# A change to a kernel

A Trainium2 kernel in Tile for eight cores. Each change is traced through the code before it is run; then its result is given, and at the end why.

## The inputs

From the reference program:

~~~python
D_MODEL = 1024
BATCH = 1
SEQ = 1024
DEPTH = 2
GRID_W = 64
CTX_LEN = 256
N_MIXERS = 2
MIXER_ATTN = 0
MIXER_POOL = 1
N_HEADS = 8
HEAD_DIM = 64
V_DIM = 2 * HEAD_DIM
QK_WIDTH = N_HEADS * 2 * HEAD_DIM
V_WIDTH = N_HEADS * V_DIM
ROPE_BASE = 10000.0
ROPE_PAIRS_PER_AXIS = HEAD_DIM // 4
POOL_WINDOWS = (2, 4, 8, 16)
N_POOL_GROUPS = len(POOL_WINDOWS)
POOL_GROUP = D_MODEL // N_POOL_GROUPS
D_FF = -(-8 * D_MODEL // (3 * 256)) * 256
Q_BLOCK = 128
ALPHA = (2.0 * DEPTH) ** 0.25
BETA = (8.0 * DEPTH) ** -0.25
LN_EPS = 1e-5
N_MOD = 6
N_ATTN_LAYERS = (DEPTH + 1) // 2
N_POOL_LAYERS = DEPTH // 2
kernel_name = "hybrid_diffattn_pool_dit_backbone"
_drawn_inputs = setup_float32
def setup_float32(seed: int = 0) -> dict:
    key = jax.random.key(0)
    ks = jax.random.split(key, 16)
    D = D_MODEL
    f32 = jnp.float32
    return {
        "x": jax.random.normal(ks[0], (BATCH, SEQ, D), f32),
        "c": jax.random.normal(ks[1], (BATCH, D), f32),
        "ctx": jax.random.normal(ks[2], (BATCH, CTX_LEN, D), f32),
        "c_ctx": jax.random.normal(ks[3], (D,), f32),
        "w_mod": jax.random.normal(ks[4], (DEPTH, D, N_MOD * D), f32) * (0.5 * D ** -0.5),
        "b_mod": jax.random.normal(ks[5], (DEPTH, N_MOD * D), f32) * 0.01,
        "ln_g": 1.0 + 0.02 * jax.random.normal(ks[6], (DEPTH, 2, D), f32),
        "ln_b": 0.02 * jax.random.normal(ks[7], (DEPTH, 2, D), f32),
        "attn_w_qkv": jax.random.normal(ks[8], (N_ATTN_LAYERS, D, QK_WIDTH + QK_WIDTH + V_WIDTH), f32) * D ** -0.5,
        "attn_lambda": 0.1 * jax.random.normal(ks[9], (N_ATTN_LAYERS, 4, HEAD_DIM), f32),
        "attn_subln_g": 1.0 + 0.02 * jax.random.normal(ks[10], (N_ATTN_LAYERS, V_DIM), f32),
        "attn_w_o": jax.random.normal(ks[11], (N_ATTN_LAYERS, V_WIDTH, D), f32) * (V_WIDTH ** -0.5 * BETA),
        "pool_w": jax.random.normal(ks[12], (N_POOL_LAYERS, N_POOL_GROUPS, POOL_GROUP, POOL_GROUP), f32) * (POOL_GROUP ** -0.5 * BETA),
        "pool_scale": 0.5 + 0.05 * jax.random.normal(ks[13], (N_POOL_LAYERS, D), f32),
        "ffn_w_in": jax.random.normal(ks[14], (DEPTH, D, 2 * D_FF), f32) * D ** -0.5,
        "ffn_w_out": jax.random.normal(ks[15], (DEPTH, D_FF, D), f32) * (D_FF ** -0.5 * BETA),
    }
def setup_float32(seed=0):
    import zlib
    import numpy as np
    out = dict(_drawn_inputs(seed))
    spreads = {}
    factors = {'ctx': 5.329, 'b_mod': 8.0, 'attn_lambda': 8.0, 'attn_subln_g': 33.722, 'pool_scale': 8.0}
    for name, (base, spread) in spreads.items():
        noise = np.random.default_rng([zlib.crc32(name.encode()), seed]).standard_normal(out[name].shape)
        drawn = base * np.exp(spread * noise) if base else spread * noise
        out[name] = __import__('jax').numpy.asarray(drawn.astype(out[name].dtype))
    for name, factor in factors.items():
        out[name] = (out[name] * factor).astype(out[name].dtype)
    return out
def setup_inputs():
    return {k: jnp.asarray(v).astype(jnp.bfloat16) for k, v in setup_float32(0).items()}
~~~

## The kernel

This version passes the check below.

~~~python
import math
import ml_dtypes
import numpy as np
import concourse.bass as bass
from concourse import mybir
BF = mybir.dt.bfloat16
F32 = mybir.dt.float32
I32 = mybir.dt.int32
ACT = mybir.ActivationFunctionType
ALU = mybir.AluOpType
AX = mybir.AxisListType
GROUPS = [list(range(8))]
ALPHA = math.sqrt(2.0)
EPS = 1e-5
FSH = 352
FT = (0, 128, 224)
NT = (5, 3)
def input_shard_spec():
    ax = ("core_a", "core_b", "hbm")
    return {"w_mod": (None, ax, None), "c": (None, ax), "c_ctx": (ax,)}
def _bf(a):
    return np.ascontiguousarray(a).astype(ml_dtypes.bfloat16)
def _tables():
    t = {}
    t["ident"] = _bf(np.eye(128))
    pos = np.arange(1024)
    inv = np.power(10000.0, -np.arange(16, dtype=np.float64) / 16)
    ang = np.concatenate([(pos // 64)[:, None] * inv, (pos % 64)[:, None] * inv], axis=-1)
    ang = ang.reshape(8, 8, 16, 32).transpose(1, 0, 2, 3).reshape(1024, 32).T
    t["cos"] = _bf(np.tile(np.cos(ang), (4, 1)))
    t["sin"] = _bf(np.tile(np.sin(ang), (4, 1)))
    perm = np.zeros((128, 128))
    for base in (0, 64):
        for i in range(32):
            perm[base + 32 + i, base + i] = -1.0
            perm[base + i, base + 32 + i] = 1.0
    t["perm"] = _bf(perm)
    m = np.zeros((128, 5, 80))
    for b in range(5):
        for r in range(8):
            for a in range(16):
                m[r * 16 + a, b, b * 16 + a] = 1.0
    t["rsum"] = _bf(m.reshape(128, 400))
    gs = np.zeros((64, 8, 128))
    for r in range(8):
        for j in range(8):
            gs[r * 8 + j, j, :] = 1.0
    t["gsel"] = _bf(gs.reshape(64, 1024))
    full = np.zeros((4, 1024, 1024))
    for w, win in enumerate((2, 4, 8, 16)):
        for s in range(1024):
            lo, hi = max(s - win // 2, 0), min(s + win - win // 2, 1024)
            full[w, lo:hi, s] = 1.0 / (hi - lo)
            full[w, s, s] -= 1.0
    d1rows = list(range(72, 128)) + list(range(8))
    tab = np.zeros((8, 128, 4, 4, 64))
    for r in range(8):
        cols = full[:, :, [r * 128 + q for q in d1rows]]
        tab[r, 0:80, 0] = cols[:, r * 128:r * 128 + 80].transpose(1, 0, 2)
        tab[r, 0:48, 1] = cols[:, r * 128 + 80:r * 128 + 128].transpose(1, 0, 2)
        for o in range(8):
            if o != r:
                tab[r, o * 8:o * 8 + 8, 2] = cols[:, o * 128:o * 128 + 8].transpose(1, 0, 2)
                tab[r, o * 8:o * 8 + 8, 3] = cols[:, o * 128 + 120:o * 128 + 128].transpose(1, 0, 2)
    t["pd1"] = _bf(tab.reshape(8, 128, 1024))
    p0 = full[:, 128:208, 128 + 8:128 + 72].transpose(1, 0, 2)
    sel = np.zeros((80, 2, 64))
    for j, q in enumerate(d1rows):
        if q < 80:
            sel[q, 0, j] = 1.0
        else:
            sel[q - 80, 1, j] = 1.0
    t["pd0"] = _bf(np.concatenate([p0.reshape(80, 256), sel.reshape(80, 128)], axis=1))
    return t
def kernel(tc, ins, outs):
    nc = tc.nc
    T = {k: nc.inline_tensor(v, name="tbl_" + k) for k, v in _tables().items()}
    T = {k: v[:] for k, v in T.items()}
    ins = {k: v[:] for k, v in ins.items()}
    pid = nc.sync.partition_id()
    sy = nc.sync
    SYNC = mybir.DependencyInfo(mybir.DependencyClass.Sync, mybir.DependencyReason.DATA)
    chain = []
    def ld(out, in_):
        d = sy.dma_start(out=out, in_=in_)
        if len(chain) >= 4:
            tc.add_manual_dep(d.ins, chain[-4].ins.name, SYNC, reason="queue depth")
        chain.append(d)
    def lds(out, in_):
        sy.dma_start(out=out, in_=in_)
    def bcast(vec, n):
        return vec.unsqueeze(0).broadcast_to((128, n))
    with tc.sbuf_pool(name="cst", bufs=1) as P, tc.psum_pool(name="ps", bufs=1) as PS:
        def ps1(tag, shape, dt=F32, name="ps"):
            return PS.tile(shape, dt, name=name + tag, tag=tag, bufs=2)
        def ps2(shape, dt=F32, name="psz"):
            return PS.tile(shape, dt, name=name, tag="z", bufs=2)
        def zpair(name):
            return [ps2([128, 512], name=name) for _ in range(2)]
        win, wout = [], []
        def loadw(L, pool):
            wi = pool.tile([128, 2, 8, FSH], BF, name=f"win{L}")
            src = ins["ffn_w_in"][L].rearrange("(k p) c -> p k c", p=128)
            for i in range(2):
                for k in range(2):
                    ld(wi[:, i, 4 * k:4 * k + 4, :], src[:, 4 * k:4 * k + 4, bass.ds(pid * FSH + i * 2816, FSH)])
            w2 = pool.tile([128, 3, 1024], BF, name=f"wout{L}")
            nc.gpsimd.memset(w2[0:32, 2, :], 0.0)
            for i in range(2):
                ld(w2[:, i, :], ins["ffn_w_out"][L, bass.ds(pid * FSH + i * 128, 128), :])
            ld(w2[32:128, 2, :], ins["ffn_w_out"][L, bass.ds(pid * FSH + 256, 96), :])
            win.append(wi)
            wout.append(w2)
        E_ctx = tc.sbuf_pool(name="early", bufs=1)
        E = E_ctx.__enter__()
        wma = E.tile([128, 2048], BF, name="wma")
        cc2 = P.tile([128, 2], BF, name="cc2")
        nc.scalar.dma_start(out=cc2[:, 0:1], in_=ins["c"].rearrange("o d -> d o"))
        nc.scalar.dma_start(out=cc2[:, 1:2], in_=ins["c_ctx"].unsqueeze(1))
        ident = P.tile([128, 128], BF, name="ident")
        nc.scalar.dma_start(out=ident[:], in_=T["ident"][:, :])
        for i in range(2):
            ld(wma[:, i * 1024:(i + 1) * 1024], ins["w_mod"][0, :, i * 1024:(i + 1) * 1024])
        mhalf = P.tile([128, 1], F32, name="mhalf")
        nc.vector.memset(mhalf[:], -0.5)
        rowsa = E.tile([128, 128], BF, name="rowsa")
        nc.vector.memset(rowsa[:], 0.0)
        rowsb = E.tile([128, 128], BF, name="rowsb")
        nc.vector.memset(rowsb[:], 0.0)
        lds(rowsa[0:96, :], ins["b_mod"].rearrange("l (a b) -> (l a) b", b=128))
        wqkv = E.tile([128, 3, 8, 128], BF, name="wqkv")
        wq_src = ins["attn_w_qkv"][0].rearrange("(k p) c -> p k c", p=128)
        def ldqkv(i):
            for k in range(2):
                ld(wqkv[:, i, 4 * k:4 * k + 4, :], wq_src[:, 4 * k:4 * k + 4, bass.ds(pid * 128 + i * 1024, 128)])
        xs = E.tile([128, 8, 1024], BF, name="xs")
        xv = ins["x"].rearrange("o (j p) d -> p (o j) d", p=128)
        for q in range(8):
            ld(xs[:, q, :], xv[:, q, :])
        ldqkv(1)
        perm = E.tile([128, 128], BF, name="perm")
        lds(perm[:], T["perm"][:, :])
        ldqkv(0)
        cos = E.tile([128, 1024], BF, name="cos")
        ld(cos[:], T["cos"][:, :])
        sin = E.tile([128, 1024], BF, name="sin")
        ld(sin[:], T["sin"][:, :])
        cs = E.tile([128, 2, 1024], BF, name="cs")
        for q in range(2):
            ld(cs[:, q, :], ins["ctx"].rearrange("o (j p) d -> p (o j) d", p=128)[:, q, :])
        ldqkv(2)
        lds(rowsb[0:32, :], ins["ln_g"].rearrange("l j (a b) -> (l j a) b", b=128))
        lds(rowsb[32:64, :], ins["ln_b"].rearrange("l j (a b) -> (l j a) b", b=128))
        lds(rowsb[64:65, :], ins["attn_subln_g"])
        lamv = E.tile([128, 256], BF, name="lamv")
        lds(lamv[:], bcast(ins["attn_lambda"].flatten(), 256))
        gbias = E.tile([8, 512], BF, name="gbias")
        for i in range(4):
            o_ = 2048 + 3072 * (i % 2)
            lds(gbias[2 * i:2 * i + 2, :], ins["b_mod"][i // 2, o_:o_ + 1024].rearrange("(a b) -> a b", b=512))
        gsel = P.tile([64, 8, 128], BF, name="gsel")
        lds(gsel[:], T["gsel"].rearrange("p (j q) -> p j q", j=8))
        wmg = E.tile([128, 4, 1024], BF, name="wmg")
        for i in range(4):
            ld(wmg[:, i, :], ins["w_mod"][i // 2, :, 2048 + 3072 * (i % 2):3072 + 3072 * (i % 2)])
        wo = P.tile([128, 8, 1024], BF, name="wo")
        for h in range(4):
            ld(wo[:, h, :], ins["attn_w_o"][0].rearrange("(h e) d -> e h d", e=128)[:, h, :])
        wmb = E.tile([128, 5, 1024], BF, name="wmb")
        for i in range(5):
            L_, o_ = ((0, 3072), (0, 4096), (1, 1024), (1, 3072), (1, 4096))[i]
            ld(wmb[:, i, :], ins["w_mod"][L_, :, o_:o_ + 1024])
        for h in range(4, 8):
            ld(wo[:, h, :], ins["attn_w_o"][0].rearrange("(h e) d -> e h d", e=128)[:, h, :])
        xown = [P.tile([80, 1024], BF, name="xown0"), P.tile([48, 1024], BF, name="xown1")]
        ld(xown[0][:], ins["x"][0, bass.ds(pid * 128, 80), :])
        ld(xown[1][:], ins["x"][0, bass.ds(pid * 128 + 80, 48), :])
        loadw(0, P)
        def exchange(dst, src, **kw):
            with tc.collective(replica_groups=GROUPS, shared_outs=[dst], sems=1) as cc:
                (recv,) = cc.sems
                n = cc.remote_dma_broadcast_einops(dst, src, remote_sem=recv, **kw)
                cc.wait_inc(recv, n, acquire=[dst])
        scv = P.tile([128, 2], BF, name="scv")
        silu = nc.scalar.activation(scv[:], cc2[:], ACT.Silu)
        pm = ps1("S", [128, 32], name="pm")
        for j in range(16):
            nc.tensor.matmul(pm[:, 2 * j:2 * j + 2], wma[:, j * 128:(j + 1) * 128], scv[:], start=True, stop=True)
        mpart = E.tile([128, 32], F32, name="mpart")
        nc.vector.tensor_copy(mpart[:], pm[:])
        mall = E.tile([128, 8, 32], F32, name="mall")
        exchange(mall[:], mpart[:], repeat="R p c -> S p R c")
        pre = nc.scalar.preload_act_table_set("natural_log_exp_and_others")
        tc.add_manual_dep(pre.ins, silu.ins.name, mybir.DependencyInfo(mybir.DependencyClass.NoSync, mybir.DependencyReason.DATA), reason="table order")
        cola = P.tile([128, 96], F32, name="cola")
        colp0 = ps1("S", [128, 128], BF, name="colp0")
        nc.tensor.transpose(colp0[:], rowsa[:], ident[:])
        nc.vector.tensor_copy(cola[:], colp0[:, 0:96])
        cols0 = P.tile([128, 16], F32, name="cols0")
        nc.vector.tensor_copy(cols0[:, 0:8], cola[:, 0:8])
        nc.vector.tensor_scalar(cols0[:, 8:16], cola[:, 8:16], 1.0, None, op0=ALU.add)
        mod1 = P.tile([128, 16, 2], F32, name="mod1")
        nc.vector.tensor_reduce(out=mod1[:].rearrange("p a b -> p (a b)"), in_=mall[:].rearrange("p r c -> p c r"), axis=AX.X, op=ALU.add)
        nc.vector.tensor_tensor(mod1[:], mod1[:], cols0[:].unsqueeze(2).broadcast_to((128, 16, 2)), op=ALU.add)
        xT = E.tile([128, 8, 1024], BF, name="xT")
        cT = E.tile([128, 8, 256], BF, name="cT")
        bk = [ps2([128, 1024], BF, name="xz")[:] for _ in range(2)] + [ps1(tg, [128, 1024], BF, name="xb")[:] for tg in ("st", "st", "m", "m", "S", "S")]
        for j in range(8):
            for k in range(8):
                nc.tensor.transpose(bk[k][:, j * 128:(j + 1) * 128], xs[:, j, k * 128:(k + 1) * 128], ident[:])
        def modulate(o, i, k, v):
            if k % 2 == 0:
                nc.scalar.activation(o, i, ACT.Identity, bias=mod1[:, k, v:v + 1], scale=mod1[:, 8 + k, v:v + 1])
            else:
                nc.vector.tensor_scalar(o, i, mod1[:, 8 + k, v:v + 1], mod1[:, k, v:v + 1], op0=ALU.mult, op1=ALU.add)
        for k in range(8):
            modulate(xT[:, k, :].rearrange("p (t j a) -> p j t a", t=8, j=8), bk[k].rearrange("p (j t a) -> p j t a", j=8, t=8), k, 0)
        qA = P.tile([128, 1024], BF, name="qA")
        qB = P.tile([128, 1024], BF, name="qB")
        kA = P.tile([128, 1280], BF, name="kA")
        kB = P.tile([128, 1280], BF, name="kB")
        for tl, sl, one in ((qA, slice(64, 128), None), (qB, slice(0, 64), None), (kA, slice(64, 128), slice(64, 65)), (kB, slice(0, 64), slice(0, 1))):
            nc.gpsimd.memset(tl[sl, :], 0.0)
            if one is not None:
                nc.gpsimd.memset(tl[one, :], 1.0)
        vaug = P.tile([128, 10, 129], BF, name="vaug")
        nc.gpsimd.memset(vaug[:, :, 128:129], 1.0)
        def rope(i, halves, dstA, dstB):
            for k in range(8):
                for h in range(2):
                    nc.tensor.matmul(halves[h], wqkv[:, i, k, :], xT[:, k, h * 512:(h + 1) * 512], start=(k == 0), stop=(k == 7))
            raw = E.tile([128, 1024], BF, name="raw", tag="raw", bufs=2)
            t1 = E.tile([128, 1024], BF, name="t1", tag="t1", bufs=1)
            t2 = E.tile([128, 1024], BF, name="t2", tag="t2", bufs=1)
            for h in range(2):
                hs = slice(h * 512, (h + 1) * 512)
                nc.scalar.copy(raw[:, hs], halves[h])
            return raw, t1, t2, dstA, dstB
        def rope_half(r, h):
            raw, t1, t2, dstA, dstB = r
            hs = slice(h * 512, (h + 1) * 512)
            pr = ps1("S", [128, 512], name="prps")
            nc.tensor.matmul(pr[:], perm[:], raw[:, hs], start=True, stop=True)
            nc.vector.tensor_tensor(t1[:, hs], raw[:, hs], cos[:, hs], op=ALU.mult)
            nc.vector.tensor_tensor(t2[:, hs], pr[:], sin[:, hs], op=ALU.mult)
            nc.vector.tensor_tensor(dstA[0:64, hs], t1[0:64, hs], t2[0:64, hs], op=ALU.add)
            nc.vector.tensor_tensor(dstB[64:128, hs], t1[64:128, hs], t2[64:128, hs], op=ALU.add)
        def ctx_half(kk):
            cb = ps1("st", [128, 4, 256], BF, name="cb")
            for k4 in range(4):
                for j in range(2):
                    nc.tensor.transpose(cb[:, k4, j * 128:(j + 1) * 128], cs[:, j, (kk * 4 + k4) * 128:(kk * 4 + k4 + 1) * 128], ident[:])
            for k4 in range(4):
                k = kk * 4 + k4
                nc.scalar.activation(cT[:, k, :], cb[:, k4, :], ACT.Identity, bias=mod1[:, k, 1:2], scale=mod1[:, 8 + k, 1:2])
        def kctx():
            ps = ps1("m", [128, 256], name="kcps")
            for k in range(8):
                nc.tensor.matmul(ps[:], wqkv[:, 1, k, :], cT[:, k, :], start=(k == 0), stop=(k == 7))
            nc.scalar.copy(kA[0:64, 1024:1280], ps[0:64, :])
            nc.scalar.copy(kB[64:128, 1024:1280], ps[64:128, :])
        def vproj(t):
            ps = ps1("m", [128, 128], name="vps")
            for k in range(8):
                lhs = xT[:, k, t * 128:(t + 1) * 128] if t < 8 else cT[:, k, (t - 8) * 128:(t - 7) * 128]
                nc.tensor.matmul(ps[:], lhs, wqkv[:, 2, k, :], start=(k == 0), stop=(k == 7))
            nc.scalar.copy(vaug[:, t, 0:128], ps[:])
        gall = P.tile([64, 512], BF, name="gall")
        grow = P.tile([128, 4, 1024], BF, name="grow")
        def gates():
            scvz = E.tile([128, 8, 8], BF, name="scvz")
            nc.vector.memset(scvz[:], 0.0)
            nc.vector.tensor_copy(scvz[:].rearrange("p a b -> p (a b)")[:, 0:64:9], scv[:, 0:1].broadcast_to((128, 8)))
            pg = ps2([8, 512], name="pg")
            for j in range(8):
                nc.tensor.matmul(pg[:], scvz[:, j, :], wmg[:, j // 2, (j % 2) * 512:(j % 2 + 1) * 512], start=(j == 0), stop=(j == 7))
            gp = E.tile([8, 512], BF, name="gp")
            nc.vector.scalar_tensor_tensor(gp[:], gbias[:], 0.125, pg[:], op0=ALU.mult, op1=ALU.add)
            exchange(gall[:], gp[:], repeat="R p c -> S (R p) c")
        def gate_row(i):
            for h in range(2):
                pgb = ps2([128, 512], name="pgb")
                nc.tensor.matmul(pgb[:], gsel[:, 2 * i + h, :], gall[:], start=True, stop=True)
                nc.scalar.mul(grow[:, i, h * 512:(h + 1) * 512], pgb[:], 1.0 / ALPHA)
        def scale_wo():
            for h in range(8):
                for hh in range(2):
                    hs = slice(hh * 512, (hh + 1) * 512)
                    nc.gpsimd.tensor_tensor(wo[:, h, hs], wo[:, h, hs], grow[:, 0, hs], op=ALU.mult)
        nlam = P.tile([128, 1], F32, name="nlam")
        def lambdas():
            lt = E.tile([128, 2, 64], F32, name="lt")
            lv = lamv[:].rearrange("p (a b e) -> p a b e", a=2, b=2)
            nc.vector.tensor_tensor(lt[:], lv[:, :, 0, :], lv[:, :, 1, :], op=ALU.mult)
            ls = P.tile([128, 2], F32, name="ls")
            nc.vector.tensor_reduce(out=ls[:], in_=lt[:], axis=AX.X, op=ALU.add)
            le = P.tile([128, 2], F32, name="le")
            nc.scalar.activation(le[:], ls[:], ACT.Exp)
            nc.vector.tensor_tensor(nlam[:], le[:, 1:2], le[:, 0:1], op=ALU.subtract)
            nc.vector.tensor_scalar(nlam[:], nlam[:], -0.2, None, op0=ALU.add)
        mpart2 = P.tile([128, 40], F32, name="mpart2")
        mall2 = P.tile([128, 8, 40], F32, name="mall2")
        colb = P.tile([128, 72], F32, name="colb")
        subg = P.tile([128, 1], F32, name="subg")
        def row_cols():
            colp = ps1("m", [128, 128], BF, name="colp")
            nc.tensor.transpose(colp[:], rowsb[:], ident[:])
            nc.vector.tensor_copy(colb[:], colp[:, 0:72])
            nc.vector.tensor_scalar(subg[:], colb[:, 64:65], 0.8, None, op0=ALU.mult)
        def mods():
            pm2 = ps2([128, 40], name="pm2")
            for j in range(40):
                nc.tensor.matmul(pm2[:, j:j + 1], wmb[:, j // 8, (j % 8) * 128:(j % 8 + 1) * 128], scv[:, 0:1], start=True, stop=True)
            nc.vector.tensor_copy(mpart2[:], pm2[:])
            exchange(mall2[:], mpart2[:], repeat="R p c -> S p R c")
        oT = [P.tile([128, 8, 16 * n], BF, name=f"oT{i}") for i, n in enumerate(NT)]
        oR = [P.tile([128, 8, 16 * n], BF, name=f"oR{i}") for i, n in enumerate(NT)]
        qs, ks = (qB, qA), (kB, kA)
        rsl = (slice(64, 128), slice(0, 64))
        row = (slice(0, 1), slice(64, 65))
        nms = []
        for t in range(3):
            nms.append(P.tile([128, 2, 64], BF, name=f"nm{t}"))
            nc.gpsimd.memset(nms[t][:], 0.0)
        epst = P.tile([128, 1], F32, name="epst")
        nc.vector.memset(epst[:], EPS)
        mxs, pts, avs, oos = {}, {}, {}, {}
        def score_slot(t, kk):
            qsl = slice(t * 128, (t + 1) * 128)
            if kk == 0:
                mxs[t] = P.tile([128, 2, 3], F32, name="mx", tag="mx", bufs=3)
            mx = mxs[t]
            if kk < 4:
                g, h = divmod(kk, 2)
                S = ps1("S", [128, 512], name="S")
                nc.tensor.matmul(S[:], qs[g][:, qsl], ks[g][:, h * 512:(h + 1) * 512], start=True, stop=True)
                nc.vector.tensor_reduce(out=mx[:, g, h:h + 1], in_=S[:], axis=AX.X, op=ALU.max)
            else:
                S = ps1("S", [128, 2, 256], name="S")
                for g in range(2):
                    nc.tensor.matmul(S[:, g, :], qs[g][:, qsl], ks[g][:, 1024:1280], start=True, stop=True)
                nc.vector.tensor_reduce(out=mx[:, :, 2], in_=S[:], axis=AX.X, op=ALU.max)
                nc.vector.tensor_reduce(out=nms[t % 3][:, :, 0:1], in_=mx[:], axis=AX.X, op=ALU.max, negate=True)
        def put_max(t):
            qsl = slice(t * 128, (t + 1) * 128)
            nmT = ps2([128, 128], BF, name="nmT")
            nc.tensor.transpose(nmT[:], nms[t % 3][:].rearrange("p a b -> p (a b)"), ident[:])
            for g in range(2):
                nc.scalar.copy(qs[g][row[g], qsl], nmT[row[g], :])
        def prob_slot(t, kk):
            qsl = slice(t * 128, (t + 1) * 128)
            if kk == 0:
                pts[t] = P.tile([128, 20, 128], BF, name="pt", tag="pt", bufs=2)
            st = ps1("st", [128, 4, 128], name="st")
            for k4 in range(4):
                g, kt = divmod(kk * 4 + k4, 10)
                nc.tensor.matmul(st[:, k4, :], ks[g][:, kt * 128:(kt + 1) * 128], qs[g][:, qsl], start=True, stop=True)
            nc.scalar.activation(pts[t][:, 4 * kk:4 * kk + 4, :], st[:], ACT.Exp, scale=0.125)
        def mix_slot(t, kk):
            if kk == 0:
                avs[t] = ps1("m", [128, 512], name="av")
            av = avs[t][:, 0:258].rearrange("p (g e) -> p g e", g=2)
            for i in range(4 * kk, 4 * kk + 4):
                g, kt = divmod(i, 10)
                nc.tensor.matmul(av[:, g, :], pts[t][:, i, :], vaug[:, kt, :], start=(kt == 0), stop=(kt == 9))
        def finish_slot(t, kk):
            av = avs[t][:, 0:258].rearrange("p (g e) -> p g e", g=2)
            if kk == 0:
                rc = P.tile([128, 3], F32, name="rc", tag="rc", bufs=2)
                nc.vector.reciprocal(rc[:, 0:2], av[:, :, 128])
                oos[t] = rc
            elif kk == 1:
                rc = oos[t]
                nc.vector.tensor_tensor(rc[:, 2:3], rc[:, 0:1], nlam[:, 0:1], op=ALU.mult)
                o1 = P.tile([128, 128], F32, name="o1", tag="o1", bufs=2)
                nc.scalar.mul(o1[:], av[:, 0, 0:128], rc[:, 2:3])
                oos[t] = rc, o1
            elif kk == 2:
                rc, o1 = oos[t]
                oo = P.tile([128, 128], F32, name="oo", tag="oo", bufs=2)
                nc.vector.scalar_tensor_tensor(oo[:], av[:, 1, 0:128], rc[:, 1:2], o1[:], op0=ALU.mult, op1=ALU.add)
                sq = P.tile([128, 128], F32, name="sq", tag="sq", bufs=2)
                ss = P.tile([128, 1], F32, name="ss", tag="ss", bufs=2)
                nc.scalar.activation(sq[:], oo[:], ACT.Square, accum_out=ss[:])
                oos[t] = oo, ss
            elif kk == 3:
                oo, ss = oos[t]
                rs_ = P.tile([128, 1], F32, name="rs_", tag="rs_", bufs=2)
                nc.scalar.activation(rs_[:], ss[:], ACT.Ln, bias=epst[:, 0:1], scale=1.0 / 128)
                nc.scalar.activation(rs_[:], rs_[:], ACT.Exp, scale=-0.5)
                oos[t] = oo, rs_
            elif kk == 4:
                oo, rs_ = oos[t]
                on = P.tile([128, 128], BF, name="on", tag="on", bufs=2)
                nc.vector.tensor_scalar(on[:], oo[:], rs_[:, 0:1], None, op0=ALU.mult)
                oos[t] = on
            elif kk == 5:
                tp = ps2([128, 128], BF, name="tp") if t < 5 else ps1("S", [128, 128], BF, name="tp")
                nc.tensor.transpose(tp[:], oos[t][:], ident[:])
                ci, tt = (0, t) if t < 5 else (1, t - 5)
                nc.scalar.mul(oT[ci][:, :, tt * 16:(tt + 1) * 16], tp[:].rearrange("p (s a) -> p s a", s=8), subg[:, 0:1])
        def round_(t, extra={}):
            for kk in range(5):
                if 0 <= t + 3 < 8:
                    score_slot(t + 3, kk)
                if 0 <= t + 1 < 8:
                    prob_slot(t + 1, kk)
                if kk == 0 and 0 <= t - 2 < 7 and t != 6:
                    finish_slot(t - 2, 5)
                if 0 <= t - 1 < 8:
                    finish_slot(t - 1, kk)
                if kk == 1 and 0 <= t + 2 < 8:
                    put_max(t + 2)
                if 0 <= t < 8:
                    mix_slot(t, kk)
                if kk in extra:
                    extra[kk]()
        def norm(z, n):
            st = P.tile([128, 2, 6], F32, name="bst", tag="bst", bufs=2)
            for h in range(2):
                nc.vector.bn_stats(st[0:n, h, :], z[h][0:n])
            mv = P.tile([128, 2], F32, name="mv", tag="mv", bufs=2)
            nc.vector.bn_aggr(mv[0:n], st[0:n].rearrange("p a b -> p (a b)"))
            rstd = P.tile([128, 1], F32, name="rstd", tag="rstd", bufs=2)
            vv = P.tile([128, 2], F32, name="vv", tag="vv", bufs=2)
            v, w = vv[0:n, 0:1], vv[0:n, 1:2]
            r = rstd[0:n]
            nc.vector.tensor_scalar(v, mv[0:n, 1:2], EPS / (ALPHA * ALPHA), 256.0, op0=ALU.add, op1=ALU.mult)
            nc.vector.tensor_scalar(r.bitcast(I32), v.bitcast(I32), -0.5, float(0x5F3759DF), op0=ALU.mult, op1=ALU.add)
            for c in (3.0, 12.0):
                nc.vector.scalar_tensor_tensor(w, r, v, r, op0=ALU.mult, op1=ALU.mult)
                nc.vector.scalar_tensor_tensor(r, w, -c, r, op0=ALU.add, op1=ALU.mult)
            nmr = P.tile([128, 1], F32, name="nmr", tag="nmr", bufs=2)
            nc.vector.scalar_tensor_tensor(nmr[0:n], mv[0:n, 0:1], -1.0, r, op0=ALU.mult, op1=ALU.mult)
            t = P.tile([128, 1024], BF, name="tn", tag="tn", bufs=3)
            nc.vector.tensor_scalar(t[0:n, 512:1024], z[1][0:n], mv[0:n, 0:1], r, op0=ALU.subtract, op1=ALU.mult)
            nc.scalar.activation(t[0:n, 0:512], z[0][0:n], ACT.Identity, bias=nmr[0:n, 0:1], scale=r)
            return t
        def affine(t, n, i, tag):
            x = P.tile([128, 1024], BF, name="x" + tag, tag="x" + tag, bufs=1)
            nc.vector.tensor_tensor(x[0:n], t[0:n], lnrow[0:n, 0, i, :], op=ALU.mult)
            nc.vector.tensor_tensor(x[0:n], x[0:n], lnrow[0:n, 1, i, :], op=ALU.add)
            return x
        def spread(L, ci, t, n):
            tp = [ps2([128, 4, n], BF, name="ftp") for _ in range(2)]
            for k in (0, 4, 1, 5, 2, 6, 3, 7):
                nc.tensor.transpose(tp[k // 4][:, k % 4, :], t[0:n, k * 128:(k + 1) * 128], ident[0:n, 0:n])
            hs = P.tile([128, 8, 80], BF, name="hs", tag="hs", bufs=2)
            hv = hs[:].rearrange("p k r -> p (k r)")[:, 0:8 * n]
            h3 = hv.rearrange("p (k r) -> p k r", k=8)
            for k in range(4):
                nc.scalar.activation(h3[:, k, :], tp[0][:, k, :], ACT.Identity, bias=Bc[L][:, k:k + 1], scale=Gc[L][:, k:k + 1])
                nc.vector.tensor_scalar(h3[:, 4 + k, :], tp[1][:, k, :], Gc[L][:, k + 4:k + 5], Bc[L][:, k + 4:k + 5], op0=ALU.mult, op1=ALU.add)
            h = Lt.tile([128, 8, 8, n], BF, name="hT", tag=f"hT{ci}", bufs=1)
            exchange(h[:].rearrange("p r k c -> p r (k c)"), hv, repeat="R p c -> S p R c")
            return h
        def ffn(L, ci, hT, nt, b0, b1, part):
            n = (b1 - b0) * 16
            hid = Lt.tile([128, 3, 4, 8, 16], BF, name="hid", tag="hid", bufs=2)
            for f, f0 in enumerate(FT):
                gu = [ps1(tg, [128, 8, n], name="gu") for tg in ("S", "st")]
                for i in range(2):
                    for k in range(8):
                        nc.tensor.matmul(gu[i][:], win[L][:, i, k, f0:f0 + 128], hT[:, :, k, b0 * 16:b0 * 16 + n], start=(k == 0), stop=(k == 7))
                sg = Lt.tile([128, 8, 64], BF, name="sg", tag="sg", bufs=2)
                nc.scalar.activation(sg[:, :, 0:n], gu[0][:], ACT.Silu)
                nc.vector.tensor_tensor(
                    hid[:, f, 0:b1 - b0].rearrange("p b r a -> p r b a"),
                    gu[1][:].rearrange("p r (b a) -> p r b a", a=16),
                    sg[:, :, 0:n].rearrange("p r (b a) -> p r b a", a=16), op=ALU.mult)
            for b in range(b1 - b0):
                for h in range(2):
                    hsl = slice(h * 512, (h + 1) * 512)
                    po = ps1("m", [128, 512], name="po")
                    for f in range(3):
                        nc.tensor.matmul(po[:], hid[:, f, b].rearrange("p r a -> p (r a)"), wout[L][:, f, hsl], start=(f == 0), stop=(f == 2))
                    nc.vector.tensor_tensor(part[:, b0 + b, hsl], po[:], grow[:, 1 + 2 * L, hsl], op=ALU.mult)
        def new_part(ci, nt):
            return Lt.tile([128, nt, 1024], BF, name="part", tag=f"part{ci}", bufs=1)
        def scatter(ci, nt, part):
            rs = Lt.tile([128, nt, 1024], BF, name="rs", tag=f"rs{ci}", bufs=1)
            exchange(rs[:].rearrange("p b c -> p (b c)"), part[:].rearrange("p b c -> p (b c)"), rearrange="R (S a) c -> S (R a) c")
            return rs
        def gather_sum(rs, nt, resid):
            n = nt * 16
            z = zpair("zf")
            for h in range(2):
                hsl = slice(h * 512, (h + 1) * 512)
                for b in range(nt):
                    nc.tensor.matmul(z[h][0:n], rsum[:, b, 0:n], rs[:, b, hsl], start=(b == 0), stop=False)
                nc.tensor.matmul(z[h][0:n], ident[0:n, 0:n], resid[0:n, hsl], start=False, stop=True)
            return z
        def oproj(ci):
            n = NT[ci] * 16
            z = zpair("zo")
            for h in range(2):
                hsl = slice(h * 512, (h + 1) * 512)
                for hd in range(8):
                    nc.tensor.matmul(z[h][0:n], oR[ci][:, hd, :], wo[:, hd, hsl], start=(hd == 0), stop=False)
                nc.tensor.matmul(z[h][0:n], ident[0:n, 0:n], xown[ci][:, hsl], start=False, stop=True)
            return z
        Gc, Bc, Gps = [], [], []
        def columns():
            mod2 = P.tile([128, 40], F32, name="mod2")
            nc.vector.tensor_reduce(out=mod2[:], in_=mall2[:].rearrange("p r c -> p c r"), axis=AX.X, op=ALU.add)
            for a, b, c in ((0, 16, 24), (16, 24, 56), (24, 40, 72)):
                nc.vector.tensor_tensor(mod2[:, a:b], mod2[:, a:b], cola[:, c:c + b - a], op=ALU.add)
            for L in range(2):
                sh = mod2[:, 0:8] if L == 0 else mod2[:, 24:32]
                sc = mod2[:, 8:16] if L == 0 else mod2[:, 32:40]
                g = colb[:, 16 * L:16 * L + 8]
                b = colb[:, 32 + 16 * L:40 + 16 * L]
                G = P.tile([128, 8], F32, name=f"G{L}")
                B = P.tile([128, 8], F32, name=f"B{L}")
                nc.vector.scalar_tensor_tensor(G[:], sc, 1.0, g, op0=ALU.add, op1=ALU.mult)
                nc.vector.scalar_tensor_tensor(B[:], sc, 1.0, b, op0=ALU.add, op1=ALU.mult)
                nc.vector.tensor_tensor(B[:], B[:], sh, op=ALU.add)
                Gc.append(G)
                Bc.append(B)
            Gp = P.tile([128, 8], F32, name="Gp")
            nc.vector.scalar_tensor_tensor(Gp[:], mod2[:, 16:24], 1.0, colb[:, 8:16], op0=ALU.add, op1=ALU.mult)
            Gps.append(Gp)
        def pool_proj(terms, resid):
            pl = [ps2([128, 4, 64], name="pl") for _ in range(2)]
            for k in (0, 4, 1, 5, 2, 6, 3, 7):
                for i, (src, n, mat) in enumerate(terms):
                    nc.tensor.matmul(pl[k // 4][:, k % 4, :], src[0:n, k * 128:(k + 1) * 128], mat(k // 2), start=(i == 0), stop=(i == len(terms) - 1))
            plT = P.tile([128, 8, 64], BF, name="plT", tag="plT", bufs=1)
            for k in range(4):
                nc.scalar.mul(plT[:, k, :], pl[0][:, k, :], Gps[0][:, k:k + 1])
                nc.vector.tensor_scalar(plT[:, 4 + k, :], pl[1][:, k, :], Gps[0][:, k + 4:k + 5], None, op0=ALU.mult)
            z = zpair("zp")
            for g in range(4):
                gsl = slice(g * 256, (g + 1) * 256)
                zg = z[g // 2][0:64, (g % 2) * 256:(g % 2 + 1) * 256]
                for k in range(2):
                    nc.tensor.matmul(zg, plT[:, 2 * g + k, :], wpool[:, 2 * g + k, :], start=(k == 0), stop=False)
                for i, (lhs, src, n) in enumerate(resid):
                    nc.tensor.matmul(zg, lhs, src[0:n, gsl], start=False, stop=(i == len(resid) - 1))
            return z
        def final(rs, x, segs, tags):
            t4 = norm(gather_sum(rs, 4, x), 64)
            y = Lt.tile([64, 1024], BF, name="y", tag="y", bufs=1)
            for h in range(2):
                hsl = slice(h * 512, (h + 1) * 512)
                nc.vector.tensor_tensor(y[:, hsl], t4[0:64, hsl], lnrow[0:64, 0, 3, hsl], op=ALU.mult)
                nc.vector.tensor_tensor(y[:, hsl], y[:, hsl], lnrow[0:64, 1, 3, hsl], op=ALU.add)
                fin = Lt.tile([64, 8, 512], BF, name="fin", tag=tags[h], bufs=1)
                exchange(fin[:], y[:, hsl], repeat="R p c -> S p R c")
                ov = outs[0][0].rearrange("(r q) d -> q r d", r=8)
                for p0, p1, q0 in segs:
                    sy.dma_start(out=ov[q0:q0 + p1 - p0, :, hsl], in_=fin[p0:p1])
        order = {mybir.EngineType.PE, mybir.EngineType.Activation, mybir.EngineType.DVE}
        with tc.manual_schedule(engines=order):
            kz = zpair("kps")
            rk = rope(1, [kz[0][:], kz[1][:]], kA, kB)
            qz = [ps1("m", [128, 512], name="qps") for _ in range(2)]
            rq = rope(0, [qz[0][:], qz[1][:]], qA, qB)
            rope_half(rk, 0)
            rope_half(rk, 1)
            ctx_half(0)
            rope_half(rq, 0)
            ctx_half(1)
            kctx()
            def both(*fs):
                return lambda: [f() for f in fs]
            def v(t):
                return lambda: vproj(t)
            round_(-3, {0: v(0), 1: v(1), 2: both(v(2), lambda: rope_half(rq, 1)), 3: both(row_cols, v(3))})
            round_(-2, {0: lambdas, 1: v(4), 2: v(5), 3: v(6), 4: gates})
            round_(-1, {0: v(7), 1: v(8), 2: v(9)})
            round_(0, {2: mods, 4: lambda: gate_row(0)})
            scale_wo()
            round_(1)
            round_(2, {2: columns})
            round_(3, {4: lambda: gate_row(1)})
            round_(4)
            round_(5)
            finish_slot(4, 5)
        exchange(oR[0][:], oT[0][:], rearrange="R p S r -> S p R r")
        E_ctx.__exit__(None, None, None)
        L_ctx = tc.tile_pool(name="late", bufs=1, reuse_waits="tile")
        Lt = L_ctx.__enter__()
        lnrow = Lt.tile([128, 2, 4, 1024], BF, name="lnrow")
        for i, nm in enumerate(("ln_g", "ln_b")):
            for L in range(2):
                ld(lnrow[:, i, 2 * L:2 * L + 2, :], bcast(ins[nm][L].flatten(), 2048).rearrange("p (a b) -> p a b", a=2))
        rsum = Lt.tile([128, 5, 80], BF, name="rsum")
        ld(rsum[:], T["rsum"].rearrange("p (b s) -> p b s", b=5))
        with tc.manual_schedule(engines=order):
            round_(6)
            z = oproj(0)
            round_(7)
            t1a = norm(z, 80)
            round_(8)
            finish_slot(7, 5)
            h0 = spread(0, 0, t1a, 80)
        exchange(oR[1][:], oT[1][:], rearrange="R p S r -> S p R r")
        x1 = [affine(t1a, 80, 0, "a")]
        p0 = new_part(0, 5)
        ffn(0, 0, h0, 5, 0, 3, p0)
        t1b = norm(oproj(1), 48)
        h1 = spread(0, 1, t1b, 48)
        ffn(0, 0, h0, 5, 3, 5, p0)
        rs0 = scatter(0, 5, p0)
        x1.append(affine(t1b, 48, 0, "b"))
        loadw(1, Lt)
        pd0 = Lt.tile([80, 384], BF, name="pd0")
        ld(pd0[:], T["pd0"][:, :])
        pd1 = Lt.tile([128, 4, 256], BF, name="pd1")
        ld(pd1[:], T["pd1"][bass.ds(pid, 1), :, :].rearrange("o p (m s) -> p (o m) s", m=4))
        wpool = Lt.tile([128, 8, 256], BF, name="wpool")
        ld(wpool[:], ins["pool_w"][0].rearrange("g (k p) o -> p (g k) o", p=128))
        pscale = Lt.tile([128, 1024], BF, name="pscale", tag="y", bufs=1)
        ld(pscale[:], bcast(ins["pool_scale"][0], 1024))
        gate_row(2)
        gate_row(3)
        nc.vector.tensor_tensor(pscale[:], pscale[:], grow[:, 2, :], op=ALU.mult)
        wv = wpool[:].rearrange("p (g k) o -> p k g o", k=2)
        for k in range(2):
            nc.vector.tensor_tensor(wv[:, k], wv[:, k], pscale[:].rearrange("p (g o) -> p g o", g=4), op=ALU.mult)
        t2a = norm(gather_sum(rs0, 5, x1[0]), 80)
        hA = Lt.tile([64, 1024], BF, name="hA")
        x2a = affine(t2a, 80, 1, "c")
        t3a = norm(pool_proj([(t2a, 80, lambda w: pd0[:, w * 64:(w + 1) * 64])], [(ident[0:80, 8:72], x2a, 80)]), 64)
        exchange(hA[:], t2a[0:8, :], repeat="R p c -> S (R p) c")
        p1 = new_part(1, 3)
        ffn(0, 1, h1, 3, 0, 3, p1)
        rs1 = scatter(1, 3, p1)
        d0 = spread(1, 0, t3a, 64)
        x3 = [affine(t3a, 64, 2, "a")]
        t2b = norm(gather_sum(rs1, 3, x1[1]), 48)
        hB = Lt.tile([64, 1024], BF, name="hB")
        exchange(hB[:], t2b[40:48, :], repeat="R p c -> S (R p) c")
        x2b = affine(t2b, 48, 1, "d")
        def m1(i, n):
            return lambda w: pd1[0:n, i, w * 64:(w + 1) * 64]
        t3b = norm(pool_proj(
            [(t2a, 80, m1(0, 80)), (t2b, 48, m1(1, 48)), (hA, 64, m1(2, 64)), (hB, 64, m1(3, 64))],
            [(pd0[:, 256:320], x2a, 80), (pd0[0:48, 320:384], x2b, 48)]), 64)
        d1 = spread(1, 1, t3b, 64)
        q0 = new_part(0, 4)
        ffn(1, 0, d0, 4, 0, 4, q0)
        r0 = scatter(0, 4, q0)
        x3.append(affine(t3b, 64, 2, "b"))
        final(r0, x3[0], [(0, 64, 8)], ("hT0", "part0"))
        q1 = new_part(1, 4)
        ffn(1, 1, d1, 4, 0, 4, q1)
        r1 = scatter(1, 4, q1)
        final(r1, x3[1], [(0, 56, 72), (56, 64, 0)], ("hT0", "part0"))
        L_ctx.__exit__(None, None, None)
~~~

## The check

Each version is built for the chip and then run in the instruction-level simulator with its race detector on. The run must end, and the outputs must be finite and agree with the reference within bounds. A version can fail by a data race, a semaphore race, a deadlock, NaN or inf, wrong values, a read of memory that it has not written, or a refusal by the build. The simulator fills memory that was never written with NaN and refuses most reads of bytes that still belong to an earlier tile. Tile gives a tile its slot at its first write; tiles of one tag take their slots in the order in which the code first writes them, while other ready work may be reordered; a deadlock over slots is found when the kernel is built. The race detector takes semaphore waits and drains, with what follows from them, as order. Queue order serves between TensorE's matmuls and transposes, except in the row-tile case below; on another engine it does not order a compute instruction's write after an earlier compute instruction's read, whatever the distance. It also counts as data races, when nothing orders them, two engines on one PSUM bank and 32-partition quadrant, reads included; two matmuls from different row tiles of one tiling mode into one bank and quadrant; and two Pool instructions in which different Q7 cores both read or both write the same 16 partitions, the cores being counted from each operand's start partition. A wait on an engine's compute instruction covers its earlier compute instructions. Most reads of SBUF or PSUM bytes last written under another tensor's name are refused, padding included.

## Change 1, to the kernel above

~~~diff
--- before.py
+++ after.py
@@ -436,7 +436,11 @@
             nc.vector.tensor_scalar(t[0:n, 512:1024], z[1][0:n], mv[0:n, 0:1], r, op0=ALU.subtract, op1=ALU.mult)
             nc.scalar.activation(t[0:n, 0:512], z[0][0:n], ACT.Identity, bias=nmr[0:n, 0:1], scale=r)
             return t
+        tail = [None]
         def affine(t, n, i, tag):
+            with tc.issue_after(tail[0].ins):
+                return affine_(t, n, i, tag)
+        def affine_(t, n, i, tag):
             x = P.tile([128, 1024], BF, name="x" + tag, tag="x" + tag, bufs=1)
             nc.vector.tensor_tensor(x[0:n], t[0:n], lnrow[0:n, 0, i, :], op=ALU.mult)
             nc.vector.tensor_tensor(x[0:n], x[0:n], lnrow[0:n, 1, i, :], op=ALU.add)
@@ -450,11 +454,14 @@
             h3 = hv.rearrange("p (k r) -> p k r", k=8)
             for k in range(4):
                 nc.scalar.activation(h3[:, k, :], tp[0][:, k, :], ACT.Identity, bias=Bc[L][:, k:k + 1], scale=Gc[L][:, k:k + 1])
-                nc.vector.tensor_scalar(h3[:, 4 + k, :], tp[1][:, k, :], Gc[L][:, k + 4:k + 5], Bc[L][:, k + 4:k + 5], op0=ALU.mult, op1=ALU.add)
+                tail[0] = nc.vector.tensor_scalar(h3[:, 4 + k, :], tp[1][:, k, :], Gc[L][:, k + 4:k + 5], Bc[L][:, k + 4:k + 5], op0=ALU.mult, op1=ALU.add)
             h = Lt.tile([128, 8, 8, n], BF, name="hT", tag=f"hT{ci}", bufs=1)
             exchange(h[:].rearrange("p r k c -> p r (k c)"), hv, repeat="R p c -> S p R c")
             return h
         def ffn(L, ci, hT, nt, b0, b1, part):
+            hid = hidden(L, hT, b0, b1)
+            project(L, hid, 0, b1 - b0, part, b0)
+        def hidden(L, hT, b0, b1):
             n = (b1 - b0) * 16
             hid = Lt.tile([128, 3, 4, 8, 16], BF, name="hid", tag="hid", bufs=2)
             for f, f0 in enumerate(FT):
@@ -468,27 +475,31 @@
                     hid[:, f, 0:b1 - b0].rearrange("p b r a -> p r b a"),
                     gu[1][:].rearrange("p r (b a) -> p r b a", a=16),
                     sg[:, :, 0:n].rearrange("p r (b a) -> p r b a", a=16), op=ALU.mult)
-            for b in range(b1 - b0):
+            return hid
+        def project(L, hid, b0, b1, part, o):
+            for b in range(b0, b1):
                 for h in range(2):
                     hsl = slice(h * 512, (h + 1) * 512)
                     po = ps1("m", [128, 512], name="po")
                     for f in range(3):
                         nc.tensor.matmul(po[:], hid[:, f, b].rearrange("p r a -> p (r a)"), wout[L][:, f, hsl], start=(f == 0), stop=(f == 2))
-                    nc.vector.tensor_tensor(part[:, b0 + b, hsl], po[:], grow[:, 1 + 2 * L, hsl], op=ALU.mult)
+                    nc.scalar.copy(part[:, o + b - b0, hsl], po[:])
         def new_part(ci, nt):
             return Lt.tile([128, nt, 1024], BF, name="part", tag=f"part{ci}", bufs=1)
-        def scatter(ci, nt, part):
-            rs = Lt.tile([128, nt, 1024], BF, name="rs", tag=f"rs{ci}", bufs=1)
+        def scatter(ci, nt, part, tag=None):
+            rs = Lt.tile([128, nt, 1024], BF, name="rs", tag=tag or f"rs{ci}", bufs=1)
             exchange(rs[:].rearrange("p b c -> p (b c)"), part[:].rearrange("p b c -> p (b c)"), rearrange="R (S a) c -> S (R a) c")
             return rs
-        def gather_sum(rs, nt, resid):
+        def gather_sum(rs, nt, resid, lhs=None):
             n = nt * 16
+            lhs = ident[0:n, 0:n] if lhs is None else lhs
+            nr = lhs.shape[0]
             z = zpair("zf")
             for h in range(2):
                 hsl = slice(h * 512, (h + 1) * 512)
                 for b in range(nt):
                     nc.tensor.matmul(z[h][0:n], rsum[:, b, 0:n], rs[:, b, hsl], start=(b == 0), stop=False)
-                nc.tensor.matmul(z[h][0:n], ident[0:n, 0:n], resid[0:n, hsl], start=False, stop=True)
+                nc.tensor.matmul(z[h][0:n], lhs, resid[0:nr, hsl], start=False, stop=True)
             return z
         def oproj(ci):
             n = NT[ci] * 16
@@ -528,7 +539,7 @@
             plT = P.tile([128, 8, 64], BF, name="plT", tag="plT", bufs=1)
             for k in range(4):
                 nc.scalar.mul(plT[:, k, :], pl[0][:, k, :], Gps[0][:, k:k + 1])
-                nc.vector.tensor_scalar(plT[:, 4 + k, :], pl[1][:, k, :], Gps[0][:, k + 4:k + 5], None, op0=ALU.mult)
+                tail[0] = nc.vector.tensor_scalar(plT[:, 4 + k, :], pl[1][:, k, :], Gps[0][:, k + 4:k + 5], None, op0=ALU.mult)
             z = zpair("zp")
             for g in range(4):
                 gsl = slice(g * 256, (g + 1) * 256)
@@ -538,18 +549,19 @@
                 for i, (lhs, src, n) in enumerate(resid):
                     nc.tensor.matmul(zg, lhs, src[0:n, gsl], start=False, stop=(i == len(resid) - 1))
             return z
-        def final(rs, x, segs, tags):
-            t4 = norm(gather_sum(rs, 4, x), 64)
-            y = Lt.tile([64, 1024], BF, name="y", tag="y", bufs=1)
+        def final(rs, nt, x, lhs, segs, ytag, ftag):
+            n = nt * 16
+            t4 = norm(gather_sum(rs, nt, x, lhs), n)
+            y = Lt.tile([64, 1024], BF, name="y", tag=ytag, bufs=1)
             for h in range(2):
                 hsl = slice(h * 512, (h + 1) * 512)
-                nc.vector.tensor_tensor(y[:, hsl], t4[0:64, hsl], lnrow[0:64, 0, 3, hsl], op=ALU.mult)
-                nc.vector.tensor_tensor(y[:, hsl], y[:, hsl], lnrow[0:64, 1, 3, hsl], op=ALU.add)
-                fin = Lt.tile([64, 8, 512], BF, name="fin", tag=tags[h], bufs=1)
-                exchange(fin[:], y[:, hsl], repeat="R p c -> S p R c")
-                ov = outs[0][0].rearrange("(r q) d -> q r d", r=8)
-                for p0, p1, q0 in segs:
-                    sy.dma_start(out=ov[q0:q0 + p1 - p0, :, hsl], in_=fin[p0:p1])
+                nc.vector.tensor_tensor(y[0:n, hsl], t4[0:n, hsl], lnrow[0:n, 0, 3, hsl], op=ALU.mult)
+                nc.vector.tensor_tensor(y[0:n, hsl], y[0:n, hsl], lnrow[0:n, 1, 3, hsl], op=ALU.add)
+            fin = Lt.tile([n, 8, 1024], BF, name="fin", tag=ftag, bufs=1)
+            exchange(fin[:], y[0:n, :], repeat="R p c -> S p R c")
+            ov = outs[0][0].rearrange("(r q) d -> q r d", r=8)
+            for p0, p1, q0 in segs:
+                sy.dma_start(out=ov[q0:q0 + p1 - p0], in_=fin[p0:p1])
         order = {mybir.EngineType.PE, mybir.EngineType.Activation, mybir.EngineType.DVE}
         with tc.manual_schedule(engines=order):
             kz = zpair("kps")
@@ -558,22 +570,25 @@
             rq = rope(0, [qz[0][:], qz[1][:]], qA, qB)
             rope_half(rk, 0)
             rope_half(rk, 1)
+            rope_half(rq, 0)
             ctx_half(0)
-            rope_half(rq, 0)
             ctx_half(1)
-            kctx()
             def both(*fs):
                 return lambda: [f() for f in fs]
             def v(t):
                 return lambda: vproj(t)
-            round_(-3, {0: v(0), 1: v(1), 2: both(v(2), lambda: rope_half(rq, 1)), 3: both(row_cols, v(3))})
-            round_(-2, {0: lambdas, 1: v(4), 2: v(5), 3: v(6), 4: gates})
-            round_(-1, {0: v(7), 1: v(8), 2: v(9)})
-            round_(0, {2: mods, 4: lambda: gate_row(0)})
+            round_(-3, {0: v(0), 1: v(1), 2: v(2), 3: kctx})
+            round_(-2, {0: lambda: rope_half(rq, 1), 1: v(3), 2: v(4), 3: v(5), 4: row_cols})
+            round_(-1, {0: v(6), 1: v(7), 2: v(8), 3: v(9)})
+            round_(0, {2: lambdas, 4: gates})
+            round_(1, {2: mods})
+            round_(2, {0: lambda: gate_row(0), 4: lambda: gate_row(1)})
             scale_wo()
-            round_(1)
-            round_(2, {2: columns})
-            round_(3, {4: lambda: gate_row(1)})
+            for i in range(3):
+                for hh in range(2):
+                    hs = slice(hh * 512, (hh + 1) * 512)
+                    nc.gpsimd.tensor_tensor(wout[0][:, i, hs], wout[0][:, i, hs], grow[:, 1, hs], op=ALU.mult)
+            round_(3, {2: columns})
             round_(4)
             round_(5)
             finish_slot(4, 5)
@@ -590,11 +605,18 @@
         with tc.manual_schedule(engines=order):
             round_(6)
             z = oproj(0)
-            round_(7)
+            for kk in range(5):
+                finish_slot(6, kk)
+            for kk in range(5):
+                mix_slot(7, kk)
+            finish_slot(5, 5)
+            finish_slot(6, 5)
             t1a = norm(z, 80)
-            round_(8)
-            finish_slot(7, 5)
+            for kk in range(3):
+                finish_slot(7, kk)
             h0 = spread(0, 0, t1a, 80)
+            for kk in range(3, 6):
+                finish_slot(7, kk)
         exchange(oR[1][:], oT[1][:], rearrange="R p S r -> S p R r")
         x1 = [affine(t1a, 80, 0, "a")]
         p0 = new_part(0, 5)
@@ -615,13 +637,15 @@
         ld(pscale[:], bcast(ins["pool_scale"][0], 1024))
         gate_row(2)
         gate_row(3)
+        for i in range(3):
+            nc.vector.tensor_tensor(wout[1][:, i, :], wout[1][:, i, :], grow[:, 3, :], op=ALU.mult)
         nc.vector.tensor_tensor(pscale[:], pscale[:], grow[:, 2, :], op=ALU.mult)
         wv = wpool[:].rearrange("p (g k) o -> p k g o", k=2)
         for k in range(2):
             nc.vector.tensor_tensor(wv[:, k], wv[:, k], pscale[:].rearrange("p (g o) -> p g o", g=4), op=ALU.mult)
         t2a = norm(gather_sum(rs0, 5, x1[0]), 80)
         hA = Lt.tile([64, 1024], BF, name="hA")
-        x2a = affine(t2a, 80, 1, "c")
+        x2a = affine_(t2a, 80, 1, "c")
         t3a = norm(pool_proj([(t2a, 80, lambda w: pd0[:, w * 64:(w + 1) * 64])], [(ident[0:80, 8:72], x2a, 80)]), 64)
         exchange(hA[:], t2a[0:8, :], repeat="R p c -> S (R p) c")
         p1 = new_part(1, 3)
@@ -632,7 +656,7 @@
         t2b = norm(gather_sum(rs1, 3, x1[1]), 48)
         hB = Lt.tile([64, 1024], BF, name="hB")
         exchange(hB[:], t2b[40:48, :], repeat="R p c -> S (R p) c")
-        x2b = affine(t2b, 48, 1, "d")
+        x2b = affine_(t2b, 48, 1, "d")
         def m1(i, n):
             return lambda w: pd1[0:n, i, w * 64:(w + 1) * 64]
         t3b = norm(pool_proj(
@@ -643,9 +667,13 @@
         ffn(1, 0, d0, 4, 0, 4, q0)
         r0 = scatter(0, 4, q0)
         x3.append(affine(t3b, 64, 2, "b"))
-        final(r0, x3[0], [(0, 64, 8)], ("hT0", "part0"))
-        q1 = new_part(1, 4)
-        ffn(1, 1, d1, 4, 0, 4, q1)
-        r1 = scatter(1, 4, q1)
-        final(r1, x3[1], [(0, 56, 72), (56, 64, 0)], ("hT0", "part0"))
+        final(r0, 4, x3[0], None, [(0, 64, 8)], "y", "hT0")
+        hid = hidden(1, d1, 0, 4)
+        q1 = [Lt.tile([128, 2, 1024], BF, name="part", tag=f"part1{i}", bufs=1) for i in range(2)]
+        project(1, hid, 0, 2, q1[0], 0)
+        r1a = scatter(1, 2, q1[0], "rs1a")
+        project(1, hid, 2, 4, q1[1], 0)
+        final(r1a, 2, x3[1], ident[0:64, 0:32], [(0, 32, 72)], "y", "hT1")
+        r1b = scatter(1, 2, q1[1], "rs1b")
+        final(r1b, 2, x3[1], ident[0:64, 32:64], [(0, 24, 104), (24, 32, 0)], "y2", "hT0")
         L_ctx.__exit__(None, None, None)
~~~

### Trace

1. The hunks in order.
 - `affine` is split: the wrapper opens `tc.issue_after(tail[0].ins)`, and `affine_` does the work on tags `xa` to `xd`.
 - `spread` and `pool_proj` record their last VectorE instruction in `tail[0]`.
 - `ffn` becomes `hidden` plus `project`. The evacuation of `po` (PSUM tag `m`) moves from a VectorE multiply by `grow` to `nc.scalar.copy`.
 - `scatter` takes a tag. `gather_sum` takes `lhs`, with `nr = lhs.shape[0]`.
 - `final` takes `nt`, `lhs`, `ytag` and `ftag`; `fin` becomes `[n, 8, 1024]`.
 - The attention schedule is reordered; GpSimd scales `wout[0]` by `grow[:, 1]`.
 - Rounds 7 and 8 are written out as slot calls; VectorE scales `wout[1]` by `grow[:, 3]`.
 - The end uses new tags `part10`, `part11`, `rs1a`, `rs1b`, `y2`, and puts `fin` in `hT0`, `hT1`, `hT0`.

2. Can `tail[0]` still be `None` at an `affine` call? The first call is `affine(t1a, 80, 0, "a")`, after `h0 = spread(0, 0, t1a, 80)` has set it. `affine(t1b...)` follows `spread(0, 1, ...)`, and those of `t3a` and `t3b` follow `spread(1, 0, ...)` and `spread(1, 1, ...)`. The `x2a` and `x2b` calls, whose results `pool_proj` reads, use `affine_`, so no edge there waits on a later tail. The edges point backwards in code order.

3. Does the attention reorder read something before it is written? `score_slot(0, 4)` reads `ks[g][:, 1024:1280]` in round -3 at kk 4; `kctx` runs as the extra of kk 3, before it. `rope_half(rq, 1)` runs in round -2, and columns 512 up are first scored for t = 4, in round 1. `vproj(9)` sits in round -1 at kk 3, before `mix_slot(0, 0)`. `lambdas` in round 0 precedes `finish_slot(0, 1)` in round 1; `row_cols` in round -2 precedes `finish_slot(0, 5)` in round 2. `gates` in round 0 precedes `gate_row(0)` and `gate_row(1)` in round 2, and both precede the GpSimd scaling. These close.

4. Are the written-out rounds 7 and 8 complete? Old round 7 gave `finish_slot(5, 5)`, `finish_slot(6, 0..4)` and `mix_slot(7, 0..4)`; old round 8 gave `finish_slot(6, 5)` and `finish_slot(7, 0..4)`; then came `finish_slot(7, 5)`. All appear once, with 6 and 7 in rising kk. Every column of `oT[1]` is still written before its exchange.

5. Are the scaled weights legal and right? `wout[0]` and `grow` are SBUF, so GpSimd may touch them; `[0:32, 2, :]` was zeroed and stays zero. Multiplying the output columns of `wout` by the gate equals multiplying the product. `nc.scalar.copy` reads fp32 PSUM and writes bf16 SBUF, which the Trainium skill on PSUM allows for ScalarE.

6. Do the split outputs index correctly? For `r1a`, n = 32, `lhs = ident[0:64, 0:32]`, nr = 64, so the residual picks rows 0 to 31 of `x3[1]`; `r1b` picks rows 32 to 63. The row table `d1rows` is 72..127 then 0..7: rows 0..31 go to 72..103, the next 24 to 104..127, the last 8 to 0..7. The segments match. `project(1, hid, 2, 4, q1[1], 0)` writes indices 0 and 1.

7. Does the added SBUF fit? Tag changes, in bytes per partition:
 - `hT0`: 8·8·80·2 = 10240 becomes 8·1024·2 = 16384, +6144.
 - `hT1`: 8·8·64·2 = 8192 becomes 16384, +8192.
 - `part10` and `part11`: 4096 each, +8192. `rs1a` and `rs1b`: +8192. `y2`: +2048.
 - `part1` and `rs1` now hold 3 blocks instead of 4: 8192 to 6144 each, -4096.
 - `part0` keeps 10240, since `p0` has 5 blocks.
 Net growth is 28672 bytes.

8. The total needs adding. Pool `cst`, in 32-byte units:
 - ident, cc2, mhalf, gsel: 2368. wo 16384, xown 4096, win0 11264, wout0 6144: running 40256.
 - scv, cola, cols0, mod1: 608. qA, qB, kA, kB: 9216. vaug 2592. gall and grow 9216: running 61888.
 - nlam, ls, le: 96. mpart2, mall2, colb, subg: 1760. oT and oR: 4096. nm and epst: 800. mx 96: running 68736.
 - pt 10240. rc, o1, oo, sq, ss, rs_, on: 3776. The norm scalars: 384: running 83136.
 - tn 6144, xa to xd 8192, hs 2560, mod2 with G, B, Gp 320, plT 1024: total 101376.

9. Pool `late`, after the change:
 - lnrow 16384, rsum 800, hT0 16384, hT1 16384, hid 6144, sg 2048: running 58144.
 - part0 10240, part1 6144, part10 and part11 8192, rs0 10240, rs1 6144, rs1a and rs1b 8192: running 107296.
 - win1 11264, wout1 6144, pd0 768, pd1 2048, wpool 4096: running 131616.
 - y, y2, hA, hB: 8192. Total 139808.
 Both pools are open together: 101376 + 139808 = 241184 bytes.

10. The Trainium skill on SBUF gives 224 KiB active per partition, about 208 KiB (212992 bytes) usable after the descriptor scratch. The earlier version comes to 241184 - 28672 = 212512, which just fits and agrees with its passing. The new total is 28192 over, and above even the raw 229376. Could `early` be sharing? `E_ctx.__exit__` has already released it before `late` opens, and it is not in the sum. Could tags of finished tiles give room? Tags hold their own slots sized to the largest tile; `rs1a` does not reuse `rs1`, nor `part10` `part1`. The suspicion stands.

11. PSUM: tags `S`, `st`, `m`, `z` with two buffers each still make eight banks; nothing is added there.

12. Weighed: ordering, indices and values closed in steps 2 to 6. The space excess is independent of any schedule and is met while the kernel is built, before anything runs. The forecast is a refusal by the build for lack of SBUF, the remaining doubt being how the pools place slots.

Verdict before the run: the build refuses it (chance of passing: 8 in 100).

### Result

The version was refused by the build.

~~~text
ValueError: Not enough space for pool "late" with 136.53125 kb per partition, max_allocated=0 in MemoryType.SB. There was 108.84375 kb per partition left
Pool allocated at kernel.py:678
~~~

## Trying a fix

Steps 7 to 10 found it: the message's 136.53125 kb is step 9's 139808 bytes for `late`, and 108.84375 kb is 111456 bytes left beside `cst`. A repair must free 28352 bytes, so the tail reuses slots of finished tiles.

~~~diff
--- before.py
+++ after.py
@@ -645,5 +645,5 @@
             nc.vector.tensor_tensor(wv[:, k], wv[:, k], pscale[:].rearrange("p (g o) -> p g o", g=4), op=ALU.mult)
         t2a = norm(gather_sum(rs0, 5, x1[0]), 80)
-        hA = Lt.tile([64, 1024], BF, name="hA")
+        hA = Lt.tile([64, 1024], BF, name="hA", tag="y2", bufs=1)
         x2a = affine_(t2a, 80, 1, "c")
         t3a = norm(pool_proj([(t2a, 80, lambda w: pd0[:, w * 64:(w + 1) * 64])], [(ident[0:80, 8:72], x2a, 80)]), 64)
@@ -655,5 +655,5 @@
         x3 = [affine(t3a, 64, 2, "a")]
         t2b = norm(gather_sum(rs1, 3, x1[1]), 48)
-        hB = Lt.tile([64, 1024], BF, name="hB")
+        hB = Lt.tile([64, 1024], BF, name="hB", tag="y", bufs=1)
         exchange(hB[:], t2b[40:48, :], repeat="R p c -> S (R p) c")
         x2b = affine_(t2b, 48, 1, "d")
@@ -670,10 +670,10 @@
         final(r0, 4, x3[0], None, [(0, 64, 8)], "y", "hT0")
         hid = hidden(1, d1, 0, 4)
-        q1 = [Lt.tile([128, 2, 1024], BF, name="part", tag=f"part1{i}", bufs=1) for i in range(2)]
+        q1 = [Lt.tile([128, 2, 1024], BF, name="part", tag=f"part{i}", bufs=1) for i in range(2)]
         project(1, hid, 0, 2, q1[0], 0)
-        r1a = scatter(1, 2, q1[0], "rs1a")
+        r1a = scatter(1, 2, q1[0], "rs0")
         project(1, hid, 2, 4, q1[1], 0)
-        final(r1a, 2, x3[1], ident[0:64, 0:32], [(0, 32, 72)], "y", "hT1")
-        r1b = scatter(1, 2, q1[1], "rs1b")
+        final(r1a, 2, x3[1], ident[0:64, 0:32], [(0, 32, 72)], "y", "hT0")
+        r1b = scatter(1, 2, q1[1], "rs1")
         final(r1b, 2, x3[1], ident[0:64, 32:64], [(0, 24, 104), (24, 32, 0)], "y2", "hT0")
         L_ctx.__exit__(None, None, None)
~~~

The parts and receive buffers save 16384 bytes, `hT1` back at 8192 saves 8192, and `hA` in `y2` and `hB` in `y` save 4096. That leaves 111136 of 111456 bytes. Each shared tag's earlier tile has its last reader earlier in the code, so no slot cycle appears. The three `fin` tiles take `hT0` in turn. The doubt is a race or value fault that the refusal hid. Chance of passing: 82 in 100.

The patched version passed the check.

The run confirms that `late` fits once the tail reuses slots, and that the hidden ordering, index or value fault which the forecast feared does not show; the patched version was not run on a chip. The patch cures the space fault for the check. It gives up separate slots: each `fin` waits for the store of the previous one in `hT0`, and `q1` and the last receive buffers wait for the earlier tiles of their tags.

## Why change 1 failed

The message gives the rule that a pool must fit in the SBUF that the open pools leave; its size for `late` equals step 9's sum, which takes each tag at its largest tile times its buffers. `E_ctx.__exit__(None, None, None)` has already closed `early`, so only `cst` stands beside `late`. Before the change `late` took 111136 bytes and had 320 to spare, which is all that protected these lines; the patch returns it to that size.

On a chip. The build refuses this version, so no program exists and nothing reaches a chip.

The trace in hindsight. The forecast was right, for the true cause. Steps 7 to 10 decided it; the total of step 9 is exact. Step 10 is false in "28192 over": the message gives 139808 - 111456 = 28352. The 160 bytes come from taking the rounded 208 KiB, 212992 bytes, as the limit. With step 8's 101376 bytes for `cst`, the message implies 212832; what holds the other 160 bytes is not printed. The result settles the doubt about how the pools place slots. Steps 2 to 6 closed ordering, indices and values; the failing version never ran, but the patched version, which keeps those lines apart from the tags of `hA`, `hB` and the tiles at the end, passed.

To carry over. When a change enlarges a tile under an existing tag or adds tags to a pool that nearly fills its room, sum every tag at its largest tile times its buffers, beside the pools still open, and leave a margin for the rounded SBUF limit.
